# A change to a kernel

A Trainium2 kernel in Tile for eight cores. Each change is traced through the code before it is run; then its result is given, and at the end why.

## The inputs

From the reference program:

~~~python
D_MODEL = 1024
BATCH = 1
SEQ = 512
DEPTH = 1
GRID_W = 64
NA_HEADS = 16
NA_HEAD_DIM = 64
ATTN_W = NA_HEADS * NA_HEAD_DIM
WIN_R = 8
WIN_C = 16
SSD_EXPAND = 2
D_INNER = SSD_EXPAND * D_MODEL
SSD_HEAD_DIM = 64
SSD_HEADS = D_INNER // SSD_HEAD_DIM
SSD_GROUPS = 8
HEADS_PER_GROUP = SSD_HEADS // SSD_GROUPS
D_STATE = 128
CONV_K = 5
CHUNK = 128
CONV_CH = D_INNER + 2 * SSD_GROUPS * D_STATE
NORM_GROUP = D_INNER // SSD_GROUPS
D_FF = 4 * D_MODEL
N_BRANCH = 2
N_IN = 3 * ATTN_W + D_INNER + CONV_CH + 2 * SSD_HEADS + N_BRANCH * D_MODEL
DN_ALPHA = (2 * DEPTH) ** 0.25
DN_BETA = (8 * DEPTH) ** -0.25
LN_EPS = 1e-5
RMS_EPS = 1e-5
kernel_name = "hybrid_natten_ssd_deepnorm_encoder"
~~~

The reference program's inputs, by name, type and shape, before any split over the cores:

~~~text
x: bfloat16 [1, 512, 1024]
ln0_g: bfloat16 [1024]
ln0_b: bfloat16 [1024]
w_in: bfloat16 [1, 1024, 11328]
conv_w: bfloat16 [1, 5, 4096]
conv_b: bfloat16 [1, 4096]
a_log: bfloat16 [1, 2, 32]
dt_bias: bfloat16 [1, 2, 32]
d_skip: bfloat16 [1, 32]
ssd_norm_w: bfloat16 [1, 2048]
rpb: bfloat16 [1, 16, 15, 31]
w_attn_br: bfloat16 [1, 1024, 1024]
w_ssd_br: bfloat16 [1, 2048, 1024]
b_gate: bfloat16 [1, 2048]
w_o: bfloat16 [1, 1024, 1024]
ln1_g: bfloat16 [1, 1024]
ln1_b: bfloat16 [1, 1024]
w_ff1: bfloat16 [1, 1024, 4096]
w_ff2: bfloat16 [1, 4096, 1024]
ln2_g: bfloat16 [1, 1024]
ln2_b: bfloat16 [1, 1024]
~~~

## The kernel

This version passes the check below.

~~~python
import ml_dtypes
import numpy as np
from concourse import bass, mybir
from concourse.libnrt import (
    TRN2_NUM_CORES_PER_NODE as NODE,
    PhysicalAddress,
    get_dma_mask_from_physical,
    logical_to_physical_core_id,
)
BF = mybir.dt.bfloat16
F32 = mybir.dt.float32
AF = mybir.ActivationFunctionType
ALU = mybir.AluOpType
AX = mybir.AxisListType
ET = mybir.EngineType
RG = [list(range(8))]
ALPHA = 2.0 ** 0.25
EPS = 1e-5
ALL = ("core_a", "core_b", "hbm")
def input_shard_spec():
    return {
        "a_log": (None, None, ALL),
        "dt_bias": (None, None, ALL),
        "d_skip": (None, ALL),
        "ssd_norm_w": (None, ALL),
        "rpb": (None, ALL, None, None),
        "w_attn_br": (None, None, "hbm"),
        "w_ssd_br": (None, None, "hbm"),
        "w_o": (None, None, "hbm"),
        "w_ff1": (None, None, "hbm"),
        "w_ff2": (None, None, "hbm"),
    }
def _constants():
    p = np.arange(128)[:, None]
    f = np.arange(128)[None, :]
    parts = [p == f, p <= f, p >= f, p > f, p < f, p == 127 - f]
    out = [m.astype(np.float32) for m in parts]
    cq = 15 - np.arange(128)[:, None] % 16
    for base, w in ((0, 0), (16, 8), (48, 32)):
        c = base + cq
        start = np.clip(c - 8, 0, 48)
        cc = w + np.arange(32)[None, :]
        ok = (cc >= start) & (cc < start + 16)
        out.append(np.where(ok, 0.0, -1e30).astype(np.float32))
    return np.concatenate(out, axis=1).astype(ml_dtypes.bfloat16)
def _mask(arm, base, src, dst):
    ps = logical_to_physical_core_id((base + src) % NODE, arm.node_id_4, trn_type="TRN2")
    pd = logical_to_physical_core_id((base + dst) % NODE, arm.node_id_4, trn_type="TRN2")
    return get_dma_mask_from_physical(ps, pd), PhysicalAddress.from_phys(pd)
def kernel(tc, ins, outs):
    nc = tc.nc
    pid = nc.partition_id()
    x = ins["x"][0]
    out = outs[0][0]
    wv = ins["w_in"][0].rearrange("(k p) n -> p k n", p=128)
    V, S, G, T = nc.vector, nc.scalar, nc.gpsimd, nc.tensor
    with (
        tc.sbuf_pool(name="w", bufs=1) as wp,
        tc.sbuf_pool(name="a", bufs=1) as ap,
        tc.sbuf_pool(name="r", bufs=2) as rp,
        tc.psum_pool(name="ps", bufs=8) as pp,
        tc.tile_pool(name="dr", bufs=1, space=bass.MemoryType.DRAM) as dp,
    ):
        def ps(shape, dt=F32):
            return pp.tile(shape, dt, tag="ps", name="ps")
        def k1(shape, dt=BF):
            return ap.tile(shape, dt, tag="k1", name="k1", bufs=13)
        def k2(shape, dt=BF):
            return ap.tile(shape, dt, tag="k2", name="k2", bufs=12)
        def k4(shape, dt=BF):
            return ap.tile(shape, dt, tag="k4", name="k4", bufs=4)
        cst = ap.tile([128, 864], BF, name="cst")
        ident, U1, L1, GT, LT, flip = (cst[:, i * 128:(i + 1) * 128] for i in range(6))
        amask = cst[:, 768:864].rearrange("p (v c) -> p v c", v=3)
        xt = [k2([128, 1024]) for a in range(4)]
        vecA = ap.tile([16, 128], BF, name="vecA")
        vecC = ap.tile([6, 512], BF, name="vecC")
        vecB = ap.tile([18, 128], BF, name="vecB")
        cw, cb_ = ins["conv_w"][0], ins["conv_b"]
        def kp(a):
            return a.rearrange("(k p) -> k p", p=128)
        loads = tc.manual_schedule(engines={ET.SP, ET.Pool})
        loads.__enter__()
        for a in (0, 2, 1, 3):
            nc.sync.dma_start(out=xt[a][:], in_=x[a * 128:(a + 1) * 128, :])
        nc.sync.dma_start(out=cst[:], in_=nc.inline_tensor(_constants(), name="cst_tab")[:, :])
        nc.sync.dma_start(out=vecA[0:8, :], in_=kp(ins["ln0_g"]))
        nc.sync.dma_start(out=vecA[8:16, :], in_=kp(ins["ln0_b"]))
        w_ea = wp.tile([128, 8, 512], BF, tag="wea", name="w_ea")
        w_eb = wp.tile([128, 8, 676], BF, tag="web", name="w_eb")
        def wload(buf, lo, off, size, mul):
            t = buf[:, :, lo:lo + size]
            nc.sync.dma_start(out=t, in_=wv[:, :, bass.ds(pid * mul + off, size)])
            return t
        w_dt = wload(w_eb, 0, 9216, 36, 4)
        w_xs = wload(w_ea, 0, 5120, 256, 256)
        w_B = wload(w_ea, 256, 7168, 128, 128)
        for v_, r0, n in ((cw, 0, 5), (cb_, 5, 1)):
            nc.sync.dma_start(out=vecC[r0:r0 + n, 0:256], in_=v_[:, bass.ds(pid * 256, 256)])
            nc.sync.dma_start(
                out=vecC[r0:r0 + n, 256:512].rearrange("k (j q) -> k j q", j=2),
                in_=v_[:, 2048:4096].rearrange("k (j q) -> k j q", j=2)[:, :, bass.ds(pid * 128, 128)])
        abc = ap.tile([128, 2, 4], BF, name="abc")
        dbc = ap.tile([128, 2, 4], BF, name="dbc")
        skb = ap.tile([128, 4], BF, name="skb")
        nc.sync.dma_start(out=dbc[:], in_=ins["dt_bias"][0].partition_broadcast(128))
        nc.sync.dma_start(out=abc[:], in_=ins["a_log"][0].partition_broadcast(128))
        w_C = wload(w_ea, 384, 8192, 128, 128)
        w_v = wload(w_eb, 36, 2048, 128, 128)
        rs = dp.tile([2, 512], BF, name="rpbs")
        rflat = ins["rpb"][0].rearrange("h a b -> h (a b)")
        nc.sync.dma_start(out=rs[:, 16:481], in_=rflat)
        nc.sync.dma_start(out=rs[:, 0:16], in_=rflat[:, 0:16])
        nc.sync.dma_start(out=rs[:, 481:512], in_=rflat[:, 0:31])
        nc.sync.dma_start(out=skb[:], in_=ins["d_skip"][0].partition_broadcast(128))
        w_k = wload(w_eb, 164, 1024, 128, 128)
        w_q = wload(w_eb, 292, 0, 128, 128)
        toep = [ap.tile([128, 272], BF, name=f"toep{h}") for h in range(2)]
        w_z = wload(w_eb, 420, 3072, 256, 256)
        def own_half(v):
            return v[bass.ds((pid % 2) * 512, 512)].rearrange("(k p) -> k p", p=128)
        nc.sync.dma_start(out=vecB[0:4, :], in_=own_half(ins["ln1_g"][0]))
        nc.sync.dma_start(out=vecB[4:8, :], in_=own_half(ins["ln1_b"][0]))
        nc.sync.dma_start(out=vecB[8:10, :], in_=kp(ins["ssd_norm_w"][0]))
        for j in range(2):
            nc.sync.dma_start(out=vecB[10 + 4 * j:14 + 4 * j, :], in_=ins["b_gate"][0, bass.ds((pid % 2) * 512 + 1024 * j, 512)].rearrange("(k p) -> k p", p=128))
        w_g = wp.tile([128, 8, 2, 512], BF, tag="wg", name="w_g")
        for j in range(2):
            nc.sync.dma_start(out=w_g[:, :, j, :], in_=wv[:, :, bass.ds((pid % 2) * 512 + 9280 + 1024 * j, 512)])
        hTo = k2([128, 8, 128])
        w_ab = wp.tile([128, 8, 512], BF, name="w_ab")
        nc.sync.dma_start(out=w_ab[:], in_=ins["w_attn_br"][0].rearrange("(k p) n -> p k n", p=128))
        w_sb = wp.tile([128, 16, 512], BF, name="w_sb", tag="wsb")
        nc.sync.dma_start(out=w_sb[:], in_=ins["w_ssd_br"][0].rearrange("(k p) n -> p k n", p=128))
        def half_rows(w, n, pair, o=0, m=None):
            base = n - (pid % 2) * n if pair else (pid % 2) * n
            return w[bass.ds(base + o, m or n), :].rearrange("(k p) n -> p k n", p=128)
        w_o = wp.tile([128, 8, 512], BF, name="w_o")
        w_1 = [wp.tile([128, 8 if i < 2 else 4, 512], BF, name=f"w_1{i}") for i in range(4)]
        for q in range(2):
            nc.sync.dma_start(out=w_o[:, 4 * q:4 * q + 4, :], in_=half_rows(ins["w_o"][0], 512, q))
        def w1_half(i, q):
            return half_rows(ins["w_ff1"][0][:, i * 512:(i + 1) * 512], 512, q)
        def w2_rows(q, o):
            return half_rows(ins["w_ff2"][0], 2048, q, o * 512, 512)
        for q in range(2):
            for i in range(4 - 2 * q):
                nc.sync.dma_start(out=w_1[i][:, 4 * q:4 * q + 4, :], in_=w1_half(i, q))
        g2 = ap.tile([128, 512], BF, name="g2")
        b2 = ap.tile([128, 512], BF, name="b2")
        loads.__exit__(None, None, None)
        sched = tc.manual_schedule(engines={ET.PE, ET.Activation, ET.DVE, ET.Pool})
        sched.__enter__()
        ones = ap.tile([128, 128], BF, name="ones")
        wrm = ap.tile([128, 512], BF, name="wrm")
        V.memset(wrm[:], 0.0)
        V.memset(ones[:], 1.0)
        raws = [k1([128, 516]) for j in range(4)]
        for j in range(4):
            V.memset(raws[j][:, 0:2], 0.0)
            V.memset(raws[j][:, 514:516], 0.0)
        mhalf = ap.tile([128, 4], F32, name="mhalf")
        V.memset(mhalf[:], -0.5)
        qz = [k1([128, 4, 8, 16]) for h in range(2)]
        for h in range(2):
            V.memset(qz[h][64 * (1 - h):64 * (1 - h) + 64], 0.0)
        vecT = ap.tile([128, 16], F32, name="vecT")
        g0, b0 = vecT[:, 0:8], vecT[:, 8:16]
        vecU = ap.tile([128, 18], F32, name="vecU")
        g1, b1, nw = vecU[:, 0:4], vecU[:, 4:8], vecU[:, 8:10]
        half = ap.tile([128, 4, 6], F32, name="half")
        hbg = ap.tile([128, 8], F32, name="hbg")
        cvb = ap.tile([128, 4], F32, name="cvb")
        def small(n, name):
            return rp.tile([128, n], F32, name=name, bufs=4)
        def stats_dve(src):
            st = small(12, "st")
            for j in range(2):
                V.bn_stats(out=st[:, 6 * j:6 * j + 6], in_=src[:, j * 512:(j + 1) * 512])
            mv = small(2, "mv")
            V.bn_aggr(out=mv[:], in_=st[:])
            return mv[:, 0:1], mv[:, 1:2]
        def stats_act(src, junk):
            m, v = small(1, "sm"), small(1, "svr")
            S.activation(junk, src, AF.Identity, scale=1.0 / 1024, accum_out=m[:])
            nm = small(1, "nm")
            S.activation(nm[:], m[:], AF.Copy, scale=-1.0 / 32)
            S.activation(junk, src, AF.Square, scale=1.0 / 32, bias=nm[:], accum_out=v[:])
            return m[:], v[:]
        def rsqrt(var):
            ve = small(1, "ve")
            V.tensor_scalar(out=ve[:], in0=var, scalar1=EPS, scalar2=None, op0=ALU.add)
            rs_ = small(1, "rstd")
            G.tensor_tensor(out=rs_[:], in0=ve[:], in1=mhalf[:, 0:1], op=ALU.pow)
            return rs_[:]
        hT = ap.tile([128, 8, 512], BF, tag="k8", name="hT")
        xn = [k2([128, 1024]) for _ in range(4)]
        pst = [[ps([128, 4, 256], BF) for _ in range(2)] for hf in range(2)]
        def norm(a, m, r):
            V.tensor_scalar(out=xn[a][:], in0=xt[a][:], scalar1=m, scalar2=r, op0=ALU.subtract, op1=ALU.mult)
        def xpose(a):
            for k in range(8):
                T.transpose(pst[a // 2][k // 4][:, k % 4, (a % 2) * 128:(a % 2) * 128 + 128], xn[a][:, k * 128:(k + 1) * 128], ident)
        KO = (0, 4, 1, 5, 2, 6, 7, 3)
        def evac(hf, ks=(0, 4, 1, 5, 2, 6, 7, 3)):
            for k in ks:
                o, i = hT[:, k, hf * 256:(hf + 1) * 256], pst[hf][k // 4][:, k % 4, :]
                if k >= 3:
                    V.tensor_scalar(out=o, in0=i, scalar1=g0[:, k:k + 1], scalar2=b0[:, k:k + 1], op0=ALU.mult, op1=ALU.add)
                else:
                    S.activation(o, i, AF.Identity, bias=b0[:, k:k + 1], scale=g0[:, k:k + 1])
        def warm(n):
            pw = ps([128, 512])
            for _ in range(n):
                T.matmul(pw[:], lhsT=ident, rhs=cst[:, 0:512], start=True, stop=True)
        def warm0(n):
            for _ in range(n):
                T.matmul(pw[:], lhsT=wrm[:, 0:128], rhs=wrm[:], start=True, stop=True)
        m0_, v0_ = stats_dve(xt[0][:])
        r0_ = rsqrt(v0_)
        m2_, v2_ = stats_act(xt[2][:], xn[2][:])
        m3_, v3_ = stats_act(xt[3][:], xn[3][:])
        m1_, v1_ = stats_dve(xt[1][:])
        r1_ = rsqrt(v1_)
        norm(0, m0_, r0_)
        r2_ = rsqrt(v2_)
        pw = ps([128, 512])
        warm0(15)
        pvA = ps([128, 16], BF)
        T.transpose(pvA[:], vecA[:], ident[0:16, 0:16])
        V.tensor_copy(vecT[:], pvA[:])
        norm(1, m1_, r1_)
        norm(2, m2_, r2_)
        xpose(0)
        warm0(1)
        xpose(1)
        xpose(2)
        warm0(3)
        evac(0, (0, 4, 1, 5))
        r3_ = rsqrt(v3_)
        evac(0, (2, 6, 7))
        norm(3, m3_, r3_)
        evac(0, (3,))
        pdt = ps([128, 4, 36])
        def dtproj(c):
            for k in KO:
                T.matmul(pdt[:, c, :], lhsT=hT[:, k, c * 128:(c + 1) * 128], rhs=w_dt[:, k, :], start=(k == KO[0]), stop=(k == KO[-1]))
        def cproj(pr, j, lo, hi):
            for k in KO:
                lhs = w_xs[:, k, j * 128:(j + 1) * 128] if j < 2 else (w_B, w_C)[j - 2][:, k, :]
                T.matmul(pr[:, lo:hi], lhsT=lhs, rhs=hT[:, k, lo:hi], start=(k == KO[0]), stop=(k == KO[-1]))
        pr = [ps([128, 512]) for j in range(2)]
        xpose(3)
        evac(1)
        dtproj(0)
        dtproj(1)
        pvC = ps([128, 4, 6], BF)
        for j in range(4):
            T.transpose(pvC[:, j, :], vecC[:, j * 128:(j + 1) * 128], ident[0:6, 0:6])
        V.tensor_scalar(out=half[:], in0=pvC[:], scalar1=0.5, scalar2=None, op0=ALU.mult)
        V.tensor_scalar(out=cvb[:], in0=pvC[:, :, 5], scalar1=0.5, scalar2=None, op0=ALU.mult)
        cproj(pr[0], 0, 0, 256)
        cproj(pr[1], 1, 0, 256)
        for c in (2, 3):
            dtproj(c)
        cproj(pr[0], 0, 256, 512)
        cproj(pr[1], 1, 256, 512)
        draw = ap.tile([128, 4, 2, 4], F32, name="draw")
        for d in range(2):
            V.tensor_tensor(out=draw[:, :, d, :], in0=pdt[:, :, 32 * d:32 * d + 4], in1=dbc[:, d:d + 1, :].to_broadcast([128, 4, 4]), op=ALU.add)
        dab = ap.tile([128, 32], F32, name="dab")
        drf = draw[:].rearrange("p a b c -> p (a b c)")
        V.scalar_tensor_tensor(out=dab[:], in0=drf, scalar=-1.0, in1=drf, op0=ALU.mult, op1=ALU.max)
        def rawcopy(j, p_, f):
            f(raws[j][:, 2:514], p_[:])
        rawcopy(0, pr[0], V.tensor_copy)
        rawcopy(1, pr[1], V.tensor_copy)
        dex = ap.tile([128, 32], F32, name="dex")
        S.activation(dex[:], dab[:], AF.Exp, scale=-1.0)
        dln = ap.tile([128, 32], F32, name="dln")
        S.activation(dln[:], dex[:], AF.Ln, bias=1.0)
        aex = ap.tile([128, 8], F32, name="aex")
        S.activation(aex[:], abc[:].rearrange("p a b -> p (a b)"), AF.Exp)
        dg = {j: k2([128, 5, 128]) for j in (0, 2, 3)}
        def diag(j):
            for k in range(5):
                V.tensor_scalar(out=dg[j][:, k, :], in0=ident, scalar1=half[:, j, k:k + 1], scalar2=None, op0=ALU.mult)
        def pconv(j):
            acc, *ps_ = (k2([128, 512], F32) for _ in range(5))
            S.activation(acc[:], raws[j][:, 0:512], AF.Identity, scale=half[:, j, 0:1], bias=cvb[:, j:j + 1])
            for k in range(1, 5):
                S.activation(ps_[k - 1][:], raws[j][:, k:k + 512], AF.Copy, scale=half[:, j, k:k + 1])
                G.tensor_tensor(out=acc[:], in0=acc[:], in1=ps_[k - 1][:], op=ALU.add)
            return acc
        def ptanh(acc):
            th = rp.tile([128, 512], BF, name="th")
            S.activation(th[:], acc[:], AF.Tanh)
            return th, acc
        diag(0)
        for h in range(2):
            src = rs[h:h + 1, 0:1]
            nc.gpsimd.dma_start(
                out=toep[h][:, 0:265],
                in_=bass.AP(tensor=src.tensor, offset=src.offset, ap=[[31, 8], [1, 16], [1, 265]]))
        nc.gpsimd.dma_start(out=hTo[:], in_=hT[:, :, bass.ds((pid // 2) * 128, 128)])
        hTa = k1([128, 4, 128])
        nc.gpsimd.dma_start(out=hTa[:], in_=hT[:, bass.ds((pid % 2) * 4, 4), bass.ds((pid // 2) * 128, 128)])
        dt = ap.tile([128, 4, 8], F32, name="dt")
        V.scalar_tensor_tensor(out=dt[:].rearrange("p a b -> p (a b)"), in0=drf, scalar=0.0, in1=dln[:], op0=ALU.max, op1=ALU.add)
        adt = ap.tile([128, 4, 8], F32, name="adt")
        V.scalar_tensor_tensor(out=adt[:], in0=dt[:], scalar=-1.0, in1=aex[:].unsqueeze(1).to_broadcast([128, 4, 8]), op0=ALU.mult, op1=ALU.mult)
        adtb = ap.tile([128, 4, 8], BF, name="adtb")
        V.tensor_copy(out=adtb[:], in_=adt[:])
        sched.__exit__(None, None, None)
        sched = tc.manual_schedule(engines={ET.PE, ET.Activation, ET.Pool, ET.SP})
        sched.__enter__()
        acc1 = pconv(1)
        def segs(c):
            rf = rp.tile([128, 4, 128], BF, name="rf")
            rb = rp.tile([128, 4, 128], BF, name="rb")
            for h in range(4):
                V.tensor_scalar(out=rf[:, h, :], in0=U1, scalar1=adt[:, c, h:h + 1], scalar2=None, op0=ALU.mult)
                V.tensor_scalar(out=rb[:, h, :], in0=L1, scalar1=adt[:, c, 4 + h:5 + h], scalar2=None, op0=ALU.mult)
            return rf, rb
        wx = k4([128, 4, 4, 128])
        def segexp(c, rf, rb):
            pg = ps([128, 4, 128])
            T.matmul(pg[:], lhsT=GT, rhs=rf[:], start=True, stop=False)
            T.matmul(pg[:], lhsT=LT, rhs=rb[:], start=False, stop=True)
            S.activation(wx[:, c], pg[:], AF.Exp)
        act = [k1([128, 512]) for j in range(4)]
        pcs = {}
        def conv(j):
            pc = pcs[j] = ps([128, 512])
            for k in range(5):
                T.matmul(pc[:], lhsT=dg[j][:, k, :], rhs=raws[j][:, k:k + 512], start=(k == 0), stop=(k == 4))
            th = rp.tile([128, 512], BF, name="th")
            S.activation(th[:], pc[:], AF.Tanh, bias=cvb[:, j:j + 1])
            pl = rp.tile([128, 512], BF, name="pl")
            S.activation(pl[:], pc[:], AF.Identity, bias=cvb[:, j:j + 1])
            return th, pl
        def silu(j, th):
            V.scalar_tensor_tensor(out=act[j][:], in0=th[0][:], scalar=1.0, in1=th[1][:], op0=ALU.add, op1=ALU.mult)
        def proj(w):
            p_ = ps([128, 512])
            for k in range(8):
                T.matmul(p_[:], lhsT=w[:, k, :], rhs=hT[:, k, :], start=(k == 0), stop=(k == 7))
            return p_
        pB = ps([128, 512])
        cproj(pB, 2, 0, 512)
        rawcopy(2, pB, S.copy)
        r_ = segs(0)
        diag(2)
        th0 = conv(0)
        pC = ps([128, 512])
        cproj(pC, 3, 0, 512)
        rawcopy(3, pC, S.copy)
        diag(3)
        bias = [k2([128, 4, 8, 32]) for h in range(2)]
        for h in range(2):
            for j in range(4):
                m0, v_ = (16, 8, 8, 0)[j], (0, 1, 1, 2)[j]
                src = toep[h][:, m0:m0 + 1]
                win = bass.AP(tensor=src.tensor, offset=src.offset, ap=[list(src.ap[0]), [31, 8], [1, 32]])
                G.tensor_tensor(out=bias[h][:, j], in0=win, in1=amask[:, v_:v_ + 1, :].to_broadcast([128, 8, 32]), op=ALU.add)
        silu(0, th0)
        segexp(0, *r_)
        r_ = segs(1)
        th2 = conv(2)
        pdec = ps([128, 3, 4, 8])
        T.matmul(pdec[:, 0, :, 0:4], lhsT=GT, rhs=adtb[:, :, 0:4], start=True, stop=True)
        T.matmul(pdec[:, 0, :, 4:8], lhsT=LT, rhs=adtb[:, :, 4:8], start=True, stop=True)
        T.matmul(pdec[:, 1, :, 0:4], lhsT=U1, rhs=adtb[:, :, 0:4], start=True, stop=True)
        T.matmul(pdec[:, 1, :, 4:8], lhsT=L1, rhs=adtb[:, :, 4:8], start=True, stop=True)
        T.matmul(pdec[:, 2, :, :], lhsT=ones[:], rhs=adtb[:], start=True, stop=True)
        dec = ap.tile([128, 3, 4, 8], F32, name="dec")
        S.activation(dec[:], pdec[:], AF.Exp)
        segexp(1, *r_)
        th1 = ptanh(acc1)
        th3 = conv(3)
        silu(1, th1)
        silu(2, th2)
        r_ = segs(2)
        sdec = ap.tile([128, 4, 8], F32, name="sdec")
        V.tensor_tensor(out=sdec[:], in0=dec[:, 0], in1=dt[:], op=ALU.mult)
        pv = proj(w_v)
        pxt = ps([128, 4, 256], BF)
        for c in range(4):
            for j in range(2):
                T.transpose(pxt[:, c, j * 128:(j + 1) * 128], act[j][:, c * 128:(c + 1) * 128], ident)
        xtok = k2([128, 4, 4, 64])
        S.copy(xtok[:].rearrange("p a b c -> p (a b c)"), pxt[:].rearrange("p a b -> p (a b)"))
        segexp(2, *r_)
        r_ = segs(3)
        BT, CT = act[2], act[3]
        pbt = ps([128, 4, 128], BF)
        for c in range(4):
            T.transpose(pbt[:, c, :], BT[:, c * 128:(c + 1) * 128], ident)
        btok = k1([128, 4, 128])
        S.copy(btok[:], pbt[:])
        silu(3, th3)
        xd = k4([128, 4, 2, 4, 64])
        xs = k4([128, 4, 2, 4, 64])
        xk = k2([128, 4, 4, 64])
        for d in range(2):
            V.tensor_tensor(out=xs[:, :, d], in0=xtok[:], in1=sdec[:, :, 4 * d:4 * d + 4].unsqueeze(3).to_broadcast([128, 4, 4, 64]), op=ALU.mult)
        G.tensor_tensor(out=xk[:], in0=xtok[:], in1=skb[:].unsqueeze(1).unsqueeze(3).to_broadcast([128, 4, 4, 64]), op=ALU.mult)
        segexp(3, *r_)
        vW = k2([128, 4, 8, 32])
        WS = (0, 8, 24, 32)
        for j in range(4):
            i = pv[:].rearrange("p (r c) -> p r c", r=8)[:, :, WS[j]:WS[j] + 32]
            S.copy(vW[:, j], i)
        pk = proj(w_k)
        pcbm = ps([128, 4, 128])
        for c in range(4):
            T.matmul(pcbm[:, c, :], lhsT=BT[:, c * 128:(c + 1) * 128], rhs=CT[:, c * 128:(c + 1) * 128], start=True, stop=True)
        kT = k1([128, 8, 64])
        S.copy(kT[:].rearrange("p a b -> p (a b)"), pk[:])
        cbU = k1([128, 4, 128])
        cbL = k1([128, 4, 128])
        cbf = k1([128, 4, 128])
        S.copy(cbf[:], pcbm[:])
        V.tensor_tensor(out=cbU[:], in0=cbf[:], in1=U1.unsqueeze(1).to_broadcast([128, 4, 128]), op=ALU.mult)
        V.tensor_tensor(out=cbL[:], in0=cbf[:], in1=L1.unsqueeze(1).to_broadcast([128, 4, 128]), op=ALU.mult)
        hst = [k1([128, 2, 4, 64]) for _ in range(3)]
        def state(i):
            for d, c in ((0, i), (1, 3 - i)):
                pst_ = ps([128, 256])
                if i:
                    hd = rp.tile([128, 4, 64], BF, name=f"hd{d}")
                    V.tensor_tensor(out=hd[:], in0=hst[i - 1][:, d], in1=dec[:, 2, c, 4 * d:4 * d + 4].unsqueeze(2).to_broadcast([128, 4, 64]), op=ALU.mult)
                T.matmul(pst_[:], lhsT=btok[:, c, :], rhs=xs[:, c, d].rearrange("p a b -> p (a b)"), start=True, stop=(i == 0))
                if i:
                    T.matmul(pst_[:], lhsT=ident, rhs=hd[:].rearrange("p a b -> p (a b)"), start=False, stop=True)
                S.copy(hst[i][:, d].rearrange("p a b -> p (a b)"), pst_[:])
        szs = [ap.tile([128, 256], BF, name=f"sz{c}") for c in range(4)]
        def zproj(c):
            pz = ps([128, 256])
            for k in range(8):
                T.matmul(pz[:], lhsT=hT[:, k, c * 128:(c + 1) * 128], rhs=w_z[:, k, :], start=(k == 0), stop=(k == 7))
            tz = rp.tile([128, 256], BF, name="tz")
            S.activation(tz[:], pz[:], AF.Tanh, scale=0.5)
            zs[c] = tz, pz
        zs = {}
        def zmul(c):
            tz, pz = zs[c]
            V.scalar_tensor_tensor(out=szs[c][:], in0=tz[:], scalar=1.0, in1=pz[:], op0=ALU.add, op1=ALU.mult)
        ms, tmps = {}, {}
        def mix(c):
            m1 = rp.tile([128, 4, 128], BF, name="mf")
            m2 = rp.tile([128, 4, 128], BF, name="mb")
            V.tensor_tensor(out=m1[:], in0=wx[:, c], in1=cbU[:, c:c + 1, :].to_broadcast([128, 4, 128]), op=ALU.mult)
            V.tensor_tensor(out=m2[:], in0=wx[:, c], in1=cbL[:, c:c + 1, :].to_broadcast([128, 4, 128]), op=ALU.mult)
            ms[c] = m1, m2
        def dirs(c):
            return [d for d in range(2) if (d == 0 and c > 0) or (d == 1 and c < 3)]
        def yoff(c):
            po = ps([128, 2, 256])
            tmp = tmps[c] = rp.tile([128, 2, 4, 64], BF, name="tmpo")
            ds_ = dirs(c)
            for d in ds_:
                h_ = hst[c - 1] if d == 0 else hst[2 - c]
                T.matmul(po[:, d, :], lhsT=CT[:, c * 128:(c + 1) * 128], rhs=h_[:, d].rearrange("p a b -> p (a b)"), start=True, stop=True)
            d0, d1 = ds_[0], ds_[-1] + 1
            V.tensor_tensor(
                out=tmp[:, d0:d1].rearrange("p a b c -> p (a b) c"),
                in0=po[:, d0:d1, :].rearrange("p a (b c) -> p (a b) c", b=4),
                in1=dec[:, 1, c, 4 * d0:4 * d1].unsqueeze(2).to_broadcast([128, 4 * (d1 - d0), 64]), op=ALU.mult)
        ysrc = k4([128, 8, 2, 128])
        v2s, rrs = {}, {}
        def ychunk(c):
            mfc, mbc = ms[c]
            py = ps([128, 256])
            T.matmul(py[:], lhsT=ident, rhs=xk[:, c].rearrange("p a b -> p (a b)"), start=True, stop=False)
            for h in range(4):
                T.matmul(py[:, h * 64:(h + 1) * 64], lhsT=mfc[:, h, :], rhs=xd[:, c, 0, h, :], start=False, stop=False)
                T.matmul(py[:, h * 64:(h + 1) * 64], lhsT=mbc[:, h, :], rhs=xd[:, c, 1, h, :], start=False, stop=False)
            ds_ = dirs(c)
            for d in ds_:
                T.matmul(py[:], lhsT=ident, rhs=tmps[c][:, d].rearrange("p a b -> p (a b)"), start=False, stop=(d == ds_[-1]))
            v2 = v2s[c] = rp.tile([128, 256], BF, name="v2", bufs=3)
            V.tensor_tensor(out=v2[:], in0=szs[c][:], in1=py[:], op=ALU.mult)
            sq = rp.tile([128, 256], BF, tag="th", name="sq")
            ssq = small(1, "ssq")
            S.activation(sq[:], v2[:], AF.Square, accum_out=ssq[:])
            sv = small(1, "sv")
            V.tensor_scalar(out=sv[:], in0=ssq[:], scalar1=1.0 / 256, scalar2=4 * EPS, op0=ALU.mult, op1=ALU.add)
            rr = rrs[c] = small(1, "rr")
            G.tensor_tensor(out=rr[:], in0=sv[:], in1=mhalf[:, 0:1], op=ALU.pow)
        def yout(c):
            yn = rp.tile([128, 256], BF, name="yn")
            V.tensor_scalar(out=yn[:], in0=v2s[c][:], scalar1=rrs[c][:], scalar2=None, op0=ALU.mult)
            pyt = [ps([128, 128], BF) for _ in range(2)] if c == 3 else [ps([128, 2, 128], BF)]
            for j in range(2):
                T.transpose(pyt[j][:] if c == 3 else pyt[0][:, j, :], yn[:, j * 128:(j + 1) * 128], ident)
            for j in range(2):
                o = ysrc[:, 2 * c:2 * c + 2, j, :]
                i = (pyt[j][:].unsqueeze(1) if c == 3 else pyt[0][:, j:j + 1, :]).to_broadcast([128, 2, 128])
                if c == 2 or (c == 3 and j == 0):
                    S.activation(o, i, AF.Copy, scale=nw[:, j:j + 1])
                else:
                    V.tensor_scalar(out=o, in0=i, scalar1=nw[:, j:j + 1], scalar2=None, op0=ALU.mult)
        nmax = ap.tile([128, 2, 4], F32, name="nmax")
        den = ap.tile([128, 2, 4], F32, name="den")
        rden = ap.tile([128, 2, 4], F32, name="rden")
        Ps, pts = {}, {}
        def scores(h, jj):
            if jj == 0:
                Ps[h] = k2([128, 4, 256])
            P_ = Ps[h]
            psc = ps([128, 2, 256])
            T.matmul(psc[:], lhsT=flip, rhs=bias[h][:, 2 * jj:2 * jj + 2].rearrange("p a b c -> p a (b c)"), start=True, stop=False)
            for u in range(2):
                j = 2 * jj + u
                T.matmul(psc[:, u, :], lhsT=qz[h][:, j].rearrange("p a b -> p (a b)"), rhs=kT[:, :, WS[j]:WS[j] + 32], start=False, stop=(u == 1))
            V.tensor_reduce(out=nmax[:, h, 2 * jj:2 * jj + 2], in_=psc[:], axis=AX.X, op=ALU.max, negate=True)
            for u in range(2):
                j = 2 * jj + u
                S.activation(P_[:, j, :], psc[:, u, :], AF.Exp, bias=nmax[:, h, j:j + 1], accum_out=den[:, h, j:j + 1])
        def softmax(h, e=None):
            P_ = Ps[h]
            V.reciprocal(out=rden[:, h, :], in_=den[:, h, :])
            for j in range(4):
                if e is not None:
                    e.activation(P_[:, j, :], P_[:, j, :], AF.Copy, scale=rden[:, h, j:j + 1])
                else:
                    V.tensor_scalar(out=P_[:, j, :], in0=P_[:, j, :], scalar1=rden[:, h, j:j + 1], scalar2=None, op0=ALU.mult)
        def ptrans(h, e=None):
            ppt = ps([128, 8, 128], BF)
            for j in range(4):
                for u in range(2):
                    T.transpose(ppt[:, 2 * j + u, :], Ps[h][:, j, u * 128:(u + 1) * 128], ident)
            pts[h] = k2([128, 8, 128])
            if e == 0:
                return ppt
            (e.tensor_copy if e is not None else S.copy)(pts[h][:], ppt[:])
        def pvmm(h):
            for j in range(4):
                for u in range(2):
                    T.matmul(ppv[64 * h:64 * h + 64, j, :], lhsT=vt[:, 2 * j + u, 64 * h:64 * h + 64], rhs=pts[h][:, 2 * j + u, :], start=(u == 0), stop=(u == 1))
        def gate(j, us):
            if j not in pgs:
                pgs[j] = ps([128, 4, 128])
            for u in us:
                for k in range(8):
                    T.matmul(pgs[j][:, u, :], lhsT=w_g[:, k, j, u * 128:(u + 1) * 128], rhs=hTo[:, k, :], start=(k == 0), stop=(k == 7))
        def gate_act(j):
            for u in range(4):
                S.activation(sg[:, j, u, :], pgs[j][:, u, :], AF.Tanh, scale=0.5, bias=hbg[:, 4 * j + u:4 * j + u + 1])
        pgs = {}
        for d in range(2):
            G.tensor_tensor(out=xd[:, :, d], in0=xtok[:], in1=dt[:, :, 4 * d:4 * d + 4].unsqueeze(3).to_broadcast([128, 4, 4, 64]), op=ALU.mult)
        pq = proj(w_q)
        for h in range(2):
            S.activation(qz[h][64 * h:64 * h + 64], pq[64 * h:64 * h + 64, :].rearrange("p (r j c) -> p j r c", r=8, j=4), AF.Copy, scale=0.125)
        state(0)
        zproj(1)
        zproj(2)
        state(1)
        scores(0, 0)
        pvt = ps([128, 8, 128], BF)
        for j in range(4):
            for u in range(2):
                T.transpose(pvt[:, 2 * j + u, :], vW[:, j, 4 * u:4 * u + 4, :].rearrange("p a b -> p (a b)"), ident)
        vt = k2([128, 8, 128])
        V.tensor_copy(out=vt[:], in_=pvt[:])
        mix(1)
        zmul(1)
        scores(0, 1)
        state(2)
        yoff(1)
        yoff(2)
        zmul(2)
        mix(2)
        scores(1, 0)
        ychunk(1)
        scores(1, 1)
        ychunk(2)
        pvB = ps([128, 18], BF)
        T.transpose(pvB[:], vecB[:], ident[0:18, 0:18])
        V.tensor_copy(out=vecU[:], in_=pvB[:])
        zproj(0)
        yoff(0)
        mix(0)
        yoff(3)
        zmul(0)
        zproj(3)
        softmax(0, S)
        mix(3)
        sg = k2([128, 2, 4, 128])
        gate(1, (0,))
        ychunk(0)
        zmul(3)
        gate(1, (1,))
        ychunk(3)
        yout(1)
        yout(2)
        V.tensor_scalar(out=hbg[:], in0=vecU[:, 10:18], scalar1=0.5, scalar2=None, op0=ALU.mult)
        gate(1, (2,))
        softmax(1)
        ppt0 = ptrans(0, 0)
        ppv = ps([128, 4, 128])
        gate(1, (3,))
        yout(0)
        yout(3)
        S.copy(pts[0][:], ppt0[:])
        arec = ap.tile([128, 8, 128], BF, name="arec")
        yrec = ap.tile([128, 8, 256], BF, name="yrec")
        with tc.collective(replica_groups=RG, shared_outs=[yrec[:]], sems=1, stream="y") as cc:
            inc = cc.remote_dma_broadcast_einops(yrec[:], ysrc[:].rearrange("p s j c -> p s (j c)"), remote_sem=cc.sems[0], rearrange="R p S f -> S p R f")
            cc.wait_inc(cc.sems[0], inc, acquire=[yrec[:]])
        pw = ps([128, 512])
        T.matmul(pw[:, 0:32], lhsT=ident, rhs=w_ea[:, 0, 0:32], start=True, stop=True)
        w_1t = wp.tile([128, 2, 4, 512], BF, tag="wea", name="w_1t")
        nc.sync.dma_start(out=w_1t[:, 0], in_=w1_half(2, 1))
        ptrans(1, V)
        gate(0, (0,))
        pvmm(0)
        gate(0, (1,))
        pvmm(1)
        gate(0, (2, 3))
        gate_act(1)
        oT = k1([128, 512])
        V.tensor_copy(out=oT[:].rearrange("p (r j c) -> p j r c", r=8, j=4), in_=ppv[:].rearrange("p j (r c) -> p j r c", r=8))
        asrc = k2([128, 4, 2, 128])
        V.tensor_copy(out=asrc[:], in_=oT[:].rearrange("p (t c) -> p t c", t=4).unsqueeze(2).to_broadcast([128, 4, 2, 128]))
        with tc.collective(replica_groups=RG, shared_outs=[arec[:]], sems=1, stream="a") as cc:
            inc = cc.remote_dma_broadcast_einops(arec[:], asrc[:].rearrange("p t d c -> p (t d) c"), remote_sem=cc.sems[0], rearrange="R p S f -> S p R f")
            cc.wait_inc(cc.sems[0], inc, acquire=[arec[:]])
        gate_act(0)
        eps = ap.tile([128, 1], F32, name="eps")
        V.memset(eps[:], EPS)
        S.activation(small(1, "junk")[:], eps[:], AF.Sqrt)
        def rsqrt2(var):
            sd = small(1, "sd")
            S.activation(sd[:], var, AF.Sqrt, bias=eps[:])
            rs_ = small(1, "rstd")
            V.reciprocal(out=rs_[:], in_=sd[:])
            return rs_[:]
        V.tensor_scalar(out=sg[:], in0=sg[:], scalar1=0.5, scalar2=0.5, op0=ALU.mult, op1=ALU.add)
        G.tensor_scalar(out=hTa[:], in0=hTa[:], scalar1=ALPHA, scalar2=None, op0=ALU.mult)
        m1 = k1([128, 4, 128])
        m0 = k1([128, 4, 128])
        mT = [k1([128, 2, 128]) for _ in range(2)]
        mR = [k1([128, 2, 128]) for _ in range(2)]
        for hf in range(2):
            pb = ps([128, 2, 128])
            for u in range(2):
                o = (2 * hf + u) * 128
                for k in range(16):
                    T.matmul(pb[:, u, :], lhsT=w_sb[:, k, o:o + 128], rhs=yrec[:, k // 2, (k % 2) * 128:(k % 2) * 128 + 128], start=(k == 0), stop=(k == 15))
            if hf == 0:
                pw = ps([128, 512])
                T.matmul(pw[:, 0:32], lhsT=ident, rhs=w_eb[:, 0, 0:32], start=True, stop=True)
                w_2a = wp.tile([128, 8, 512], BF, tag="web", name="w_2a")
                nc.sync.dma_start(out=w_2a[:, 0:4, :], in_=w2_rows(0, 0))
                nc.sync.dma_start(out=w_1t[:, 1], in_=w1_half(3, 1))
                nc.sync.dma_start(out=g2[:], in_=ins["ln2_g"][0, bass.ds((pid % 2) * 512, 512)].partition_broadcast(128))
                nc.sync.dma_start(out=b2[:], in_=ins["ln2_b"][0, bass.ds((pid % 2) * 512, 512)].partition_broadcast(128))
            V.tensor_tensor(out=m1[:, 2 * hf:2 * hf + 2], in0=sg[:, 1, 2 * hf:2 * hf + 2], in1=pb[:], op=ALU.mult)
        for hf in range(2):
            pa = ps([128, 2, 128])
            for u in range(2):
                o = (2 * hf + u) * 128
                for k in range(8):
                    T.matmul(pa[:, u, :], lhsT=w_ab[:, k, o:o + 128], rhs=arec[:, k, :], start=(k == 0), stop=(k == 7))
            V.tensor_tensor(out=m0[:, 2 * hf:2 * hf + 2], in0=sg[:, 0, 2 * hf:2 * hf + 2], in1=pa[:], op=ALU.mult)
            V.tensor_tensor(out=mT[hf][:], in0=m0[:, 2 * hf:2 * hf + 2], in1=m1[:, 2 * hf:2 * hf + 2], op=ALU.add)
        def exchange(src, dst, stream):
            k = len(src)
            with tc.collective(replica_groups=RG, shared_outs=[d_[:] for d_ in dst], sems=k, alternate_barrier_sems=True, stream=stream) as cc:
                n = 0
                for arm in tc.SwitchCoreId([mybir.EngineType.Pool], n=4 * NODE):
                    r = arm.logical % 8
                    mask, pa_ = _mask(arm, arm.logical - r, r, r ^ 1)
                    n = bin(mask).count("1")
                    for j in range(k):
                        cc.remote_dma(dst[j][:], src[j][:], remote_sem=cc.sems[j], pid=pa_.pnc, routing_id=pa_.rid, dma_engine_mask=mask)
                for j in range(k):
                    cc.wait_inc(cc.sems[j], n, acquire=[dst[j][:]])
        def pair_norm(p_, stream, warmup):
            st = small(12, "st")
            for j in range(2):
                V.bn_stats(out=st[:, 6 * j:6 * j + 6], in_=p_[j][:])
            mvs = ap.tile([128, 2], F32, name="mvs" + stream)
            mvr = ap.tile([128, 2], F32, name="mvr" + stream)
            V.bn_aggr(out=mvs[:], in_=st[:])
            exchange([mvs], [mvr], stream)
            warmup()
            mvt = small(2, "mvt")
            mvd = small(1, "mvd")
            hd_ = small(1, "mvh")
            mvt2 = small(2, "mvt2")
            V.tensor_scalar(out=mvt[:], in0=mvs[:], scalar1=0.5, scalar2=None, op0=ALU.mult)
            V.scalar_tensor_tensor(out=hd_[:], in0=mvr[:, 0:1], scalar=-0.5, in1=mvt[:, 0:1], op0=ALU.mult, op1=ALU.add)
            V.scalar_tensor_tensor(out=mvt2[:], in0=mvr[:], scalar=0.5, in1=mvt[:], op0=ALU.mult, op1=ALU.add)
            V.scalar_tensor_tensor(out=mvd[:], in0=hd_[:], scalar=hd_[:], in1=mvt2[:, 1:2], op0=ALU.mult, op1=ALU.add)
            r = rsqrt2(mvd[:])
            nmr = small(1, "nmr")
            V.scalar_tensor_tensor(out=nmr[:], in0=mvt2[:, 0:1], scalar=-1.0, in1=r, op0=ALU.mult, op1=ALU.mult)
            return mvt2[:, 0:1], r, nmr[:]
        pmx = [ps([128, 256]) for _ in range(2)]
        exchange(mT, mR, "m")
        for k in range(4):
            T.matmul(pmx[k // 2][:, (k % 2) * 128:(k % 2) * 128 + 128], lhsT=hTa[:, k, :], rhs=ident, start=(k % 2 == 0), stop=False, skip_group_check=True)
        for k in range(4):
            for j in range(2):
                T.matmul(pmx[j][:], lhsT=mT[k // 2][:, k % 2, :], rhs=w_o[:, k, j * 256:(j + 1) * 256], start=False, stop=False, skip_group_check=True)
        for hf, j in ((0, 0), (0, 1), (1, 0), (1, 1)):
            for k in range(2):
                T.matmul(pmx[j][:], lhsT=mR[hf][:, k, :], rhs=w_o[:, 4 + 2 * hf + k, j * 256:(j + 1) * 256], start=False, stop=(hf == 1 and k == 1), skip_group_check=True)
        mean, r, nmr = pair_norm(pmx, "s", lambda: warm(12))
        junk = ap.tile([128, 32], BF, name="junk")
        S.copy(junk[:], w_g[:, 0, 0, 0:32])
        w_2b = wp.tile([128, 16, 512], BF, tag="wg", name="w_2b")
        nc.sync.dma_start(out=w_2b[:, 0:4, :], in_=w2_rows(0, 2))
        xn1 = [k1([128, 256]) for _ in range(2)]
        V.tensor_scalar(out=xn1[0][:], in0=pmx[0][:], scalar1=mean, scalar2=r, op0=ALU.subtract, op1=ALU.mult)
        S.activation(xn1[1][:], pmx[1][:], AF.Identity, bias=nmr, scale=r)
        pt1 = [ps([128, 2, 128], BF) for _ in range(2)]
        h1 = [k1([128, 2, 128]) for _ in range(2)]
        h1r = [k1([128, 2, 128]) for _ in range(2)]
        for k in range(4):
            T.transpose(pt1[k // 2][:, k % 2, :], xn1[k // 2][:, (k % 2) * 128:(k % 2) * 128 + 128], ident)
        for k in (0, 2, 1, 3):
            i, o = pt1[k // 2][:, k % 2, :], h1[k // 2][:, k % 2, :]
            if k < 2:
                V.tensor_scalar(out=o, in0=i, scalar1=g1[:, k:k + 1], scalar2=b1[:, k:k + 1], op0=ALU.mult, op1=ALU.add)
            else:
                S.activation(o, i, AF.Identity, bias=b1[:, k:k + 1], scale=g1[:, k:k + 1])
        exchange(h1, h1r, "h")
        uT = [k1([128, 4, 128]) for _ in range(4)]
        uR = [k1([128, 4, 128]) for _ in range(4)]
        pu = [ps([128, 4, 128]) for _ in range(4)]
        def ff1(i, src, q):
            ks = (0, 2, 1, 3) if i == 0 else range(4)
            for u, k in ([(u, k) for k in ks for u in range(4)] if i == 0 else [(u, k) for u in range(4) for k in ks]):
                T.matmul(pu[i][:, u, :], lhsT=(w_1t[:, i - 2, k, :] if q == 1 and i > 1 else w_1[i][:, 4 * q + k, :])[:, u * 128:(u + 1) * 128], rhs=src[k // 2][:, k % 2, :], start=(q == 0 and u == 0 and k == 0), stop=(q == 1 and k == 3), skip_group_check=True)
        ff1(0, h1, 0)
        pw = ps([128, 512])
        pw = ps([128, 512])
        T.matmul(pw[:, 0:32], lhsT=ident, rhs=w_sb[:, 0, 0:32], start=True, stop=True)
        w_2c = wp.tile([128, 8, 512], BF, tag="wsb", name="w_2c")
        nc.sync.dma_start(out=w_2c[:, 0:4, :], in_=w2_rows(1, 2))
        nc.sync.dma_start(out=w_2a[:, 4:8, :], in_=w2_rows(0, 1))
        nc.sync.dma_start(out=w_2b[:, 4:8, :], in_=w2_rows(0, 3))
        for o in range(2):
            nc.sync.dma_start(out=w_2b[:, 8 + 4 * o:12 + 4 * o, :], in_=w2_rows(1, o))
        nc.sync.dma_start(out=w_2c[:, 4:8, :], in_=w2_rows(1, 3))
        for i in range(1, 4):
            ff1(i, h1, 0)
        for i in range(4):
            ff1(i, h1r, 1)
            ru = rp.tile([128, 4, 128], BF, name="ru")
            S.activation(ru[:], pu[i][:], AF.Relu)
            V.tensor_tensor(out=uT[i][:], in0=ru[:], in1=ru[:], op=ALU.mult)
        exchange(uT, uR, "u")
        hown = k1([128, 4, 128])
        for j in range(2):
            G.tensor_scalar(out=hown[:, 2 * j:2 * j + 2], in0=h1[j][:], scalar1=ALPHA, scalar2=None, op0=ALU.mult)
        gat = [k4([128, 4, 2, 256]) for _ in range(2)]
        for g_ in gat:
            G.memset(g_[:], 0.0)
        pf = [ps([128, 256]) for _ in range(2)]
        def ff2(src, w_, first, last):
            for u, j in ([(u, j) for j in range(2) for u in range(4)] if last else [(u, j) for u in range(4) for j in range(2)]):
                T.matmul(pf[j][:], lhsT=src[:, u, :], rhs=w_[:, u, j * 256:(j + 1) * 256], start=(first and u == 0), stop=(last and u == 3), skip_group_check=True)
        for i in range(4):
            ff2(uT[i], w_2a[:, 4 * i:4 * i + 4] if i < 2 else w_2b[:, 4 * i - 8:4 * i - 4], i == 0, False)
        for k in range(4):
            T.matmul(pf[k // 2][:, (k % 2) * 128:(k % 2) * 128 + 128], lhsT=hown[:, k, :], rhs=ident, start=False, stop=False, skip_group_check=True)
        for i in range(4):
            ff2(uR[i], w_2b[:, 8 + 4 * i:12 + 4 * i] if i < 2 else w_2c[:, 4 * i - 8:4 * i - 4], False, i == 3)
        mean, r, nmr = pair_norm(pf, "t", lambda: None)
        o2 = [k1([128, 256]) for _ in range(2)]
        c0 = k1([128, 256], F32)
        V.scalar_tensor_tensor(out=c0[:], in0=pf[0][:], scalar=mean, in1=g2[:, 0:256], op0=ALU.subtract, op1=ALU.mult)
        x1 = k1([128, 256])
        S.activation(x1[:], pf[1][:], AF.Identity, bias=nmr, scale=r)
        V.scalar_tensor_tensor(out=o2[0][:], in0=c0[:], scalar=r, in1=b2[:, 0:256], op0=ALU.mult, op1=ALU.add)
        V.tensor_tensor(out=x1[:], in0=x1[:], in1=g2[:, 256:512], op=ALU.mult)
        V.tensor_tensor(out=o2[1][:], in0=x1[:], in1=b2[:, 256:512], op=ALU.add)
        with tc.collective(replica_groups=RG, shared_outs=[g_[:] for g_ in gat], sems=2, alternate_barrier_sems=True, stream="g") as cc:
            for arm in tc.SwitchCoreId([mybir.EngineType.Pool], n=4 * NODE):
                r = arm.logical % 8
                base = arm.logical - r
                mask, pa_ = _mask(arm, base, r, 0)
                for j in range(2):
                    cc.remote_dma(gat[j][:, r // 2, r % 2, :], o2[j][:], remote_sem=cc.sems[j], pid=pa_.pnc, routing_id=pa_.rid, dma_engine_mask=mask)
                if r == 0:
                    for j in range(2):
                        cc.wait_inc(cc.sems[j], sum(bin(_mask(arm, base, q, 0)[0]).count("1") for q in range(8)), acquire=[gat[j][:]])
        for j in range(2):
            for c, e in ((0, nc.sync), (1, nc.scalar)):
                e.dma_start(out=out[:, c * 512 + j * 256:c * 512 + j * 256 + 256].rearrange("(t p) d -> p t d", p=128), in_=gat[j][:, :, c, :])
        sched.__exit__(None, None, None)
~~~

## The check

Each version is built for the chip and then run in the instruction-level simulator with its race detector on. The run must end, and the outputs must be finite and agree with the reference within bounds. A version can fail by a data race, a semaphore race, a deadlock, NaN or inf, wrong values, a read of memory that it has not written, or a refusal by the build. The simulator fills memory that was never written with NaN and refuses most reads of bytes that still belong to an earlier tile. Tile gives a tile its slot at its first write; tiles of one tag take their slots in the order in which the code first writes them, while other ready work may be reordered; a deadlock over slots is found when the kernel is built.

## Change 1, to the kernel above

~~~diff
--- before.py
+++ after.py
@@ -468,7 +468,7 @@
                 in0=po[:, d0:d1, :].rearrange("p a (b c) -> p (a b) c", b=4),
                 in1=dec[:, 1, c, 4 * d0:4 * d1].unsqueeze(2).to_broadcast([128, 4 * (d1 - d0), 64]), op=ALU.mult)
         ysrc = k4([128, 8, 2, 128])
-        v2s, rrs = {}, {}
+        v2s, rrs, ssqs, yns, pyts = {}, {}, {}, {}, {}
         def ychunk(c):
             mfc, mbc = ms[c]
             py = ps([128, 256])
@@ -482,21 +482,24 @@
             v2 = v2s[c] = rp.tile([128, 256], BF, name="v2", bufs=3)
             V.tensor_tensor(out=v2[:], in0=szs[c][:], in1=py[:], op=ALU.mult)
             sq = rp.tile([128, 256], BF, tag="th", name="sq")
-            ssq = small(1, "ssq")
+            ssq = ssqs[c] = small(1, "ssq")
             S.activation(sq[:], v2[:], AF.Square, accum_out=ssq[:])
+        def ypow(c):
             sv = small(1, "sv")
-            V.tensor_scalar(out=sv[:], in0=ssq[:], scalar1=1.0 / 256, scalar2=4 * EPS, op0=ALU.mult, op1=ALU.add)
+            V.tensor_scalar(out=sv[:], in0=ssqs[c][:], scalar1=1.0 / 256, scalar2=4 * EPS, op0=ALU.mult, op1=ALU.add)
             rr = rrs[c] = small(1, "rr")
             G.tensor_tensor(out=rr[:], in0=sv[:], in1=mhalf[:, 0:1], op=ALU.pow)
-        def yout(c):
-            yn = rp.tile([128, 256], BF, name="yn")
+        def ynorm(c):
+            yn = yns[c] = rp.tile([128, 256], BF, name="yn")
             V.tensor_scalar(out=yn[:], in0=v2s[c][:], scalar1=rrs[c][:], scalar2=None, op0=ALU.mult)
-            pyt = [ps([128, 128], BF) for _ in range(2)] if c == 3 else [ps([128, 2, 128], BF)]
+        def ytrans(c):
+            pyts[c] = [ps([128, 128], BF) for _ in range(2)] if c == 3 else [ps([128, 2, 128], BF)]
             for j in range(2):
-                T.transpose(pyt[j][:] if c == 3 else pyt[0][:, j, :], yn[:, j * 128:(j + 1) * 128], ident)
+                T.transpose(pyts[c][j][:] if c == 3 else pyts[c][0][:, j, :], yns[c][:, j * 128:(j + 1) * 128], ident)
+        def yevac(c):
             for j in range(2):
                 o = ysrc[:, 2 * c:2 * c + 2, j, :]
-                i = (pyt[j][:].unsqueeze(1) if c == 3 else pyt[0][:, j:j + 1, :]).to_broadcast([128, 2, 128])
+                i = (pyts[c][j][:].unsqueeze(1) if c == 3 else pyts[c][0][:, j:j + 1, :]).to_broadcast([128, 2, 128])
                 if c == 2 or (c == 3 and j == 0):
                     S.activation(o, i, AF.Copy, scale=nw[:, j:j + 1])
                 else:
@@ -520,7 +523,6 @@
                 S.activation(P_[:, j, :], psc[:, u, :], AF.Exp, bias=nmax[:, h, j:j + 1], accum_out=den[:, h, j:j + 1])
         def softmax(h, e=None):
             P_ = Ps[h]
-            V.reciprocal(out=rden[:, h, :], in_=den[:, h, :])
             for j in range(4):
                 if e is not None:
                     e.activation(P_[:, j, :], P_[:, j, :], AF.Copy, scale=rden[:, h, j:j + 1])
@@ -577,16 +579,22 @@
         ychunk(1)
         scores(1, 1)
         ychunk(2)
+        ypow(1)
+        ypow(2)
         pvB = ps([128, 18], BF)
         T.transpose(pvB[:], vecB[:], ident[0:18, 0:18])
         V.tensor_copy(out=vecU[:], in_=pvB[:])
         zproj(0)
         yoff(0)
+        yoff(3)
+        zproj(3)
+        sched.__exit__(None, None, None)
+        sched = tc.manual_schedule(engines={ET.PE, ET.Activation, ET.Pool, ET.SP, ET.DVE})
+        sched.__enter__()
+        V.reciprocal(out=rden[:].rearrange("p a b -> p (a b)"), in_=den[:].rearrange("p a b -> p (a b)"))
+        softmax(0, S)
         mix(0)
-        yoff(3)
         zmul(0)
-        zproj(3)
-        softmax(0, S)
         mix(3)
         sg = k2([128, 2, 4, 128])
         gate(1, (0,))
@@ -594,32 +602,42 @@
         zmul(3)
         gate(1, (1,))
         ychunk(3)
-        yout(1)
-        yout(2)
+        ynorm(1)
+        ynorm(2)
+        gate(1, (2,))
+        ypow(0)
+        ytrans(1)
+        ytrans(2)
+        ypow(3)
+        yevac(1)
+        yevac(2)
+        gate(1, (3,))
         V.tensor_scalar(out=hbg[:], in0=vecU[:, 10:18], scalar1=0.5, scalar2=None, op0=ALU.mult)
-        gate(1, (2,))
-        softmax(1)
         ppt0 = ptrans(0, 0)
-        ppv = ps([128, 4, 128])
-        gate(1, (3,))
-        yout(0)
-        yout(3)
+        ynorm(0)
+        ynorm(3)
+        ytrans(0)
+        ytrans(3)
+        yevac(0)
+        yevac(3)
         S.copy(pts[0][:], ppt0[:])
         arec = ap.tile([128, 8, 128], BF, name="arec")
         yrec = ap.tile([128, 8, 256], BF, name="yrec")
         with tc.collective(replica_groups=RG, shared_outs=[yrec[:]], sems=1, stream="y") as cc:
             inc = cc.remote_dma_broadcast_einops(yrec[:], ysrc[:].rearrange("p s j c -> p s (j c)"), remote_sem=cc.sems[0], rearrange="R p S f -> S p R f")
             cc.wait_inc(cc.sems[0], inc, acquire=[yrec[:]])
+        softmax(1)
+        ppv = ps([128, 4, 128])
+        gate(0, (0, 1))
         pw = ps([128, 512])
         T.matmul(pw[:, 0:32], lhsT=ident, rhs=w_ea[:, 0, 0:32], start=True, stop=True)
         w_1t = wp.tile([128, 2, 4, 512], BF, tag="wea", name="w_1t")
         nc.sync.dma_start(out=w_1t[:, 0], in_=w1_half(2, 1))
+        gate(0, (2,))
         ptrans(1, V)
-        gate(0, (0,))
         pvmm(0)
-        gate(0, (1,))
+        gate(0, (3,))
         pvmm(1)
-        gate(0, (2, 3))
         gate_act(1)
         oT = k1([128, 512])
         V.tensor_copy(out=oT[:].rearrange("p (r j c) -> p j r c", r=8, j=4), in_=ppv[:].rearrange("p j (r c) -> p j r c", r=8))
@@ -628,6 +646,9 @@
         with tc.collective(replica_groups=RG, shared_outs=[arec[:]], sems=1, stream="a") as cc:
             inc = cc.remote_dma_broadcast_einops(arec[:], asrc[:].rearrange("p t d c -> p (t d) c"), remote_sem=cc.sems[0], rearrange="R p S f -> S p R f")
             cc.wait_inc(cc.sems[0], inc, acquire=[arec[:]])
+        sched.__exit__(None, None, None)
+        sched = tc.manual_schedule(engines={ET.PE, ET.Activation, ET.Pool, ET.SP})
+        sched.__enter__()
         gate_act(0)
         eps = ap.tile([128, 1], F32, name="eps")
         V.memset(eps[:], EPS)
~~~

### Trace

1. Hunks in order.
 - Dictionaries: `ssqs`, `yns`, `pyts` are added.
 - `ychunk` now stops after the Square; the add and the pow move to `ypow(c)`. `yout` splits into `ynorm` (tag `yn`), `ytrans` (tag `ps`) and `yevac` (`ysrc`).
 - `softmax` loses its `reciprocal`; one reciprocal over all of `rden`/`den` replaces the two.
 - After `ychunk(2)`: `ypow(1)`, `ypow(2)`, then `yoff(3)` and `zproj(3)` move up. The manual section closes and a new one opens with `ET.DVE` added.
 - Inside the new section: reciprocal, `softmax(0, S)`, `mix(0)`, `zmul(0)`, `mix(3)`, the gates, `ychunk(0)`, `zmul(3)`, `ychunk(3)`, then the norm, transpose and evacuation steps in a new order. `softmax(1)` moves behind the "y" collective, and the `gate(0, …)` pieces move.
 - After the "a" collective the section without DVE reopens.

2. Names and first writes. `ssqs[c]` is set by `ssq = ssqs[c] = small(1, "ssq")` in `ychunk(c)`. `ypow(1)` and `ypow(2)` follow `ychunk(1)` and `ychunk(2)`; `ypow(0)` and `ypow(3)` follow `ychunk(0)` and `ychunk(3)`. `rrs[c]` is written by `ypow(c)` before each `ynorm(c)`, and `yns[c]` by `ynorm(c)` before `ytrans(c)`. The orders are 1,2 then 0,3 in each case, so no name is read before it is set.

3. The reciprocal. `den` is `[128, 2, 4]`, filled by accumulator outputs of `scores(0,0)`, `(0,1)`, `(1,0)` and `(1,1)`, all above it. Both flattened views are `[128, 8]` fp32 in SBUF, a legal DVE operand. `softmax(0, S)` and `softmax(1)` both read `rden` after it. All eight columns have a writer.

4. Small tags. `ssq`, `sv` and `rr` each have `bufs=4` and four tiles over c = 1,2,0,3. Within the four calls no tile has to displace an earlier one of them.

5. Tag `tmpo`, 2 slots. `yoff(1)` and `yoff(2)` fill both. `yoff(0)` needs the slot of `tmps[1]`, whose last reader is the `lhsT=ident` matmul in `ychunk(1)`, earlier on PE. `yoff(3)` needs `tmps[2]`, read in `ychunk(2)`, also earlier. The same holds for `mf`/`mb`: `mix(0)` and `mix(3)` displace `ms[1]` and `ms[2]`, whose readers are already queued on PE. These cases close.

6. Tag `tz`, 2 slots: tiles come in the order 1,2,0,3. `zproj(0)` displaces `tz` of 1, read by `zmul(1)`; `zproj(3)` displaces `tz` of 2, read by `zmul(2)`. Both reads are on DVE in the earlier section and wait for nothing that follows.

7. Tag `v2`: `v2 = v2s[c] = rp.tile([128, 256], BF, name="v2", bufs=3)`, a line that the change leaves alone. First writes run in code order:
 - `ychunk(1)`: slot 0.
 - `ychunk(2)`: slot 1.
 - `ychunk(0)`: slot 2.
 - `ychunk(3)`: the fourth tile, which needs one of the three slots released.

 Who releases them? The readers of `v2s[c]` are the Square in `ychunk(c)` and `V.tensor_scalar(out=yn[:], in0=v2s[c][:], scalar1=rrs[c][:], …)` in `ynorm(c)`. The second is the last reader. `ynorm(1)` and `ynorm(2)` stand after `ychunk(3)`, and `ynorm(0)` stands later still. So no slot is free until a DVE instruction that the code places after the fourth write.

8. Could DVE run `ynorm(1)` first? In the version before, the order was the same in the text: `ychunk(3)`, then `yout(1)`. That section was `engines={ET.PE, ET.Activation, ET.Pool, ET.SP}`, without DVE, so the normalisation of chunk 1 was ready work that could be moved ahead of the fourth `v2` write. Its input `rrs[1]` came from Pool work already queued. The new section is entered with `engines={ET.PE, ET.Activation, ET.Pool, ET.SP, ET.DVE}`, and both `ychunk(3)` and `ynorm(1)` lie inside it: it opens before the reciprocal and closes only after the "a" collective. A manual schedule that names DVE keeps DVE's instructions in written order, which is why the helper was split so finely. The Trainium skill's PSUM page states that the VectorE queue is strict FIFO, so the engine itself will not pass a blocked instruction either.

9. The cycle in full: the write `V.tensor_tensor(out=v2[:], in0=szs[3]…)` waits for a release of `v2s[1]`, `v2s[2]` or `v2s[0]`. Each release waits for `ynorm(1)`, `ynorm(2)` or `ynorm(0)`. Each of those sits behind that write on DVE. `ypow(1)` and `ypow(2)` stand ahead of that write, but they read no `v2` tile, so they free nothing of `v2`. Is there a fourth slot somewhere? `sq` uses tag `th`, `yn` its own tag, and no other tile carries `v2`. The cycle stands on every schedule that honours the section.

10. Remaining places. `yn` has 2 slots: `ynorm(0)` comes after `ytrans(1)`, so its displaced reader is earlier on PE. For PSUM, around `ychunk(3)` the live tiles are at most `pz` of 0 and 3, the two `po`, `pgs[1]` and the two `py`, seven of eight. Later there are `pgs[1]`, `ppt0`, three `pyt`, then `pgs[0]`, `pw` and `ppt1`; the evacuations of `pyt` are queued before the `gate(0, …)` writes need room. `ppv` is first written in `pvmm(0)`, after `ptrans(1, V)`, which follows `softmax(1)`. No second cycle appears.

11. `w_ea` is last read by the `pw` matmul before `w_1t` takes its slot, as the unchanged lines arrange. The collectives keep their semaphores and their order, "y" before "a".

12. Weighing: names, operands, PSUM count and the other tags hold. The `v2` tag has three slots for four tiles whose only releasing reads now follow the fourth write on an engine held in order. That is certain and is met while slots are assigned, before any value is computed. The forecast is a deadlock over slots, reported by the build. The remaining doubt is how strictly the section binds DVE's order, since its implementation is left out.

Verdict before the run: it deadlocks (chance of passing: 5 in 100).

### Result

The version deadlocked.

~~~text
concourse.bass_interp.DeadlockException: Deadlock detected!
Tile v2_943 (needed by I-944, InstTensorTensor from kernel.py::483) is waiting for a slot of tag 'v2' (without tag= or offset=, a tile's tag is its name) of pool 'r' (bufs=3); all of that tag's slots are held by v2_810, v2_834, v2_918.
Tile w_1t_1044 (needed by I-1045, InstDMACopy from kernel.py::635) is waiting for a slot of tag 'wea' of pool 'w' (bufs=1); all of that tag's slots are held by w_ea_132.
If the tiles on a line above must be live at the same time, raise bufs= for their tag or give some of them another tag.
Core 0, ins I-947, InstActivation from kernel.py::486 deadlocked waiting for instruction I-944, InstTensorTensor from kernel.py::483 to complete in instruction I-947
Core 0, ins I-949, InstTensorScalarPtr from kernel.py::494 deadlocked waiting for instruction I-944, InstTensorTensor from kernel.py::483 to start in instruction I-949
Core 0, ins I-951, InstTensorScalarPtr from kernel.py::494 deadlocked waiting for instruction I-949, InstTensorScalarPtr from kernel.py::494 to start in instruction I-951
Core 0, ins I-961, InstTensorScalarPtr from kernel.py::489 deadlocked waiting for instruction I-951, InstTensorScalarPtr from kernel.py::494 to start in instruction I-961
Core 0, ins I-963, InstTensorTensor from kernel.py::491 deadlocked waiting for instruction I-961, InstTensorScalarPtr from kernel.py::489 to complete in instruction I-963
Core 0, ins I-965, InstMatmult from kernel.py::498 deadlocked waiting for instruction I-949, InstTensorScalarPtr from kernel.py::494 to complete in instruction I-965
Core 0, ins I-966, InstMatmult from kernel.py::498 deadlocked waiting for instruction I-949, InstTensorScalarPtr from kernel.py::494 to complete in instruction I-966
Core 0, ins I-966, InstMatmult from kernel.py::498 deadlocked waiting for instruction I-965, InstMatmult from kernel.py::498 to start in instruction I-966
Core 0, ins I-968, InstMatmult from kernel.py::498
~~~

## Trying a fix

Steps 7 to 9 found it: I-944 at line 483 needs v2_943, while v2_810, v2_834 and v2_918 await `ynorm` reads placed behind it on DVE. The `w_1t_1044` line is likely a consequence. A fourth `v2` slot keeps the change's DVE order; moving `ynorm(1)` would alter it.

~~~diff
--- before.py
+++ after.py
@@ -480,5 +480,5 @@
             for d in ds_:
                 T.matmul(py[:], lhsT=ident, rhs=tmps[c][:, d].rearrange("p a b -> p (a b)"), start=False, stop=(d == ds_[-1]))
-            v2 = v2s[c] = rp.tile([128, 256], BF, name="v2", bufs=3)
+            v2 = v2s[c] = rp.tile([128, 256], BF, name="v2", bufs=4)
             V.tensor_tensor(out=v2[:], in0=szs[c][:], in1=py[:], op=ALU.mult)
             sq = rp.tile([128, 256], BF, tag="th", name="sq")
~~~

Exactly four `v2` tiles are written, so the fourth no longer waits for a read behind it. The slot adds 512 bytes per partition; the three SBUF pools sum to about 198,000 of roughly 213,000 usable bytes. `yn` and `tz` release through earlier work, and PSUM stays within eight tiles. The remaining risk is a second cycle in the ordered section that the first one hid, which looks small. Chance of passing: 90 in 100.

The patched version passed the check.

The run confirms that a fourth `v2` slot ends the deadlock and that no second one was hidden behind it; the patched version was not run on a chip. The patch cures the fault and adds no ordering. It gives up 512 bytes per partition and no part of the change. Writing `ynorm(1)` before `ychunk(3)` is another place to mend, untested. The SBUF total in the forecast is an estimate that the pass does not verify.

## Why change 1 failed

The deciding rule is that an engine named in a manual section keeps its written order, so a tile's write cannot wait for a read placed behind it on that engine. The message's "to start" edges between DVE instructions show it. In the kernel before the change, the text order and `bufs=3` were the same, but the section omitted DVE, so the normalisation of chunk 1 could be scheduled ahead of the fourth write.

On a chip. The build stops while the instructions are being ordered, so no program exists and nothing reaches a chip.

The trace in hindsight. The forecast was right, and by the real cause. Steps 7 to 9 decided it and hold. Step 8 rested partly on a guess about how strictly a section naming DVE binds its order; the message's edges between DVE instructions settle that doubt, which step 12 had left open. The pass of the patched version also bears out step 10, that no second slot cycle exists among the other tags.

To carry over. When a change adds an engine to a manual schedule or moves a tile's last read later, count that tag's first writes against `bufs` plus the slots released ahead of each write. A write that exceeds that sum deadlocks if every read that could release a slot stands behind it on an engine held in order, or depends on work that does.
